# A change to a kernel

A Trainium2 kernel in Tile. Each change is traced through the code before it is run; then its result is given, and at the end why.

## The inputs

From the reference program:

~~~python
D_MODEL = 1024
BATCH = 1
SEQ = 256
DEPTH = 2
N_MIXERS = 2
N_POOL_GROUPS = 4
POOL_GROUP = D_MODEL // N_POOL_GROUPS
POOL_WINDOWS = (2, 4, 8, 16)
N_HEADS = 16
QK_NOPE = 64
QK_ROPE = 32
V_HEAD = 64
Q_LORA = D_MODEL // 4
KV_LORA = D_MODEL // 8
ROPE_THETA = 10000.0
D_FF = 11 * D_MODEL // 4
Q_BLOCK = 128
EPS = 1e-6
N_MOD = 9
N_POOL_LAYERS = (DEPTH + 1) // 2
N_MLA_LAYERS = DEPTH // 2
ATTN_SCALE = (QK_NOPE + QK_ROPE) ** -0.5
kernel_name = "hybrid_pool_mla_macaron_encoder"
_drawn_inputs = setup_inputs
def setup_inputs(seed: int = 0) -> dict:
    key = jax.random.key(seed)
    ks = jax.random.split(key, 20)
    n = jax.random.normal
    f32 = jnp.float32
    return {
        "x": n(ks[0], (BATCH, SEQ, D_MODEL), f32),
        "c": n(ks[1], (BATCH, D_MODEL), f32),
        "ada_w": n(ks[2], (DEPTH, D_MODEL, N_MOD * D_MODEL), f32) * (0.5 * D_MODEL ** -0.5),
        "ada_b": n(ks[3], (DEPTH, N_MOD * D_MODEL), f32) * 0.01,
        "norm_g": 1.0 + 0.05 * n(ks[4], (DEPTH, 6, D_MODEL), f32),
        "ffn_w_in": n(ks[5], (DEPTH, 2, D_MODEL, 2 * D_FF), f32) * D_MODEL ** -0.5,
        "ffn_w_out": n(ks[6], (DEPTH, 2, D_FF, D_MODEL), f32) * D_FF ** -0.5,
        "pool_w": n(ks[7], (N_POOL_LAYERS, N_POOL_GROUPS, POOL_GROUP, POOL_GROUP), f32) * POOL_GROUP ** -0.5,
        "pool_b": n(ks[8], (N_POOL_LAYERS, N_POOL_GROUPS, POOL_GROUP), f32) * 0.01,
        "pool_scale": 1.0 + 0.05 * n(ks[9], (N_POOL_LAYERS, D_MODEL), f32),
        "mla_w_in": n(ks[10], (N_MLA_LAYERS, D_MODEL, Q_LORA + KV_LORA + QK_ROPE), f32) * D_MODEL ** -0.5,
        "mla_q_norm": 1.0 + 0.05 * n(ks[11], (N_MLA_LAYERS, Q_LORA), f32),
        "mla_kv_norm": 1.0 + 0.05 * n(ks[12], (N_MLA_LAYERS, KV_LORA), f32),
        "mla_w_uq": n(ks[13], (N_MLA_LAYERS, Q_LORA, N_HEADS, QK_NOPE + QK_ROPE), f32) * Q_LORA ** -0.5,
        "mla_w_uk": n(ks[14], (N_MLA_LAYERS, KV_LORA, N_HEADS, QK_NOPE), f32) * KV_LORA ** -0.5,
        "mla_w_uv": n(ks[15], (N_MLA_LAYERS, KV_LORA, N_HEADS, V_HEAD), f32) * KV_LORA ** -0.5,
        "mla_w_o": n(ks[16], (N_MLA_LAYERS, N_HEADS * V_HEAD, D_MODEL), f32) * (N_HEADS * V_HEAD) ** -0.5,
    }
def setup_inputs(seed=0):
    import zlib
    import numpy as np
    out = dict(_drawn_inputs(seed))
    spreads = {}
    factors = {'pool_b': 4.215, 'mla_q_norm': 5.6}
    for name, (base, spread) in spreads.items():
        noise = np.random.default_rng([zlib.crc32(name.encode()), seed]).standard_normal(out[name].shape)
        drawn = base * np.exp(spread * noise) if base else spread * noise
        out[name] = __import__('jax').numpy.asarray(drawn.astype(out[name].dtype))
    for name, factor in factors.items():
        out[name] = (out[name] * factor).astype(out[name].dtype)
    return out
~~~

## The kernel

This version passes the check below. Parts that the changes do not touch are left out, as marked.

~~~python
import math
from contextlib import ExitStack
import numpy as np
import concourse.bass as bass
import concourse.tile as tile
from concourse import mybir
from concourse.masks import make_identity
from concourse._compat import with_exitstack
F32 = mybir.dt.float32
F32R = mybir.dt.float32r
AF = mybir.ActivationFunctionType
ALU = mybir.AluOpType
AX = mybir.AxisListType
P = 128
D = 1024
S = 256
NT = S // P
KD = D // P
# ... lines 19 to 56 left out
):
    nc = tc.nc
    PSUM = bass.MemoryType.PSUM
    cpool = ctx.enter_context(tc.tile_pool(name="const", bufs=1))
    hlp = ctx.enter_context(tc.tile_pool(name="hl", bufs=N_HL))
    rawp = ctx.enter_context(tc.tile_pool(name="raw", bufs=N_RAW))
    rowp = ctx.enter_context(tc.tile_pool(name="row", bufs=2))
    smallp = ctx.enter_context(tc.tile_pool(name="small", bufs=2))
    statp = ctx.enter_context(tc.tile_pool(name="stat", bufs=4))
    psum = ctx.enter_context(tc.tile_pool(name="psum", bufs=2, space=PSUM))
# ... lines 67 to 70 left out
    def tr_tile(name):
        return psum.tile([P, 512], F32, tag="tr", name=name)
    def acc_tile(t, name):
        return [psum.tile([P, 512], F32, tag=f"acc{t}{hf}", name=f"{name}_{hf}", bufs=1) for hf in range(2)]
    def hT_tile(t, part, name):
        return rowp.tile([P, KD, P], F32R, tag=f"hT{part}{t}", name=name, bufs=1)
# ... lines 77 to 80 left out
        nc.tensor.matmul(ps, lhsT=lh, rhs=rh, start=first, stop=False)
        nc.tensor.matmul(ps, lhsT=lh, rhs=rl, start=False, stop=False)
        nc.tensor.matmul(ps, lhsT=ll, rhs=rh, start=False, stop=last)
    def warm(n, tag, bufs):
        scratch = psum.tile([P, 512], F32, tag=tag, name="warm", bufs=bufs)
        def more(n):
            for _ in range(n):
                nc.tensor.matmul(scratch[:, 0:P], lhsT=ident, rhs=ident, start=True, stop=True)
        more(n)
        return more
    c_col = cpool.tile([P, KD], F32, name="c_col")
    nc.sync.dma_start(c_col, c_in.rearrange("o (p k) -> p (o k)", k=KD))
# ... lines 93 to 95 left out
    ident = cpool.tile([P, P], F32, name="ident")
    make_identity(nc, ident)
# ... lines 98 to 104 left out
    sc = cpool.tile([P, KD], F32, name="sc")
# ... lines 106 to 110 left out
    def load_columns(parts, base):
        rows = rowp.tile([P, 512], F32, tag="bc", name="rows", bufs=4)[:, :P]
        n = 0
        for ap in parts:
            r = ap.shape[0]
            nc.sync.dma_start(rows[n : n + r, :], ap)
            n += r
        def turn():
            ps = tr_tile("ps_cols")
            nc.tensor.transpose(ps[:, :n], rows[:n, :], ident[:n, :n])
# ... lines 121 to 133 left out
    class Bulk:
# ... lines 135 to 143 left out
        def index(self, key):
            return next((i for i, t in enumerate(self.tasks) if t[0] == key), -1)
# ... lines 146 to 216 left out
    def ada_vector(layer, m, finish, hold=None, prefetch=None):
        st = {}
        wv = ada_w[layer].rearrange("(p k) n -> p k n", k=KD)
# ... lines 220 to 233 left out
                    st["acc"] = rowp.tile([P, D], F32, tag="acc", name=f"aacc{layer}{m}", bufs=3)
# ... lines 235 to 244 left out
    def ada_half(layer, m, hf, accs, pieces=(1, 1)):
        st = {}
        wv = ada_w[layer].rearrange("(p k) n -> p k n", k=KD)
        c0 = m * D + hf * 512
        def load(q):
            def go():
                raw = raw_tile(f"adah{m}{hf}{q}")
                rv = raw.rearrange("p (k n) -> p k n", k=4)
                for k in range(0, 4, 4 // pieces[q]):
                    ks = slice(k, k + 4 // pieces[q])
# ... lines 255 to 261 left out
                    accs[m] = rowp.tile([P, D], F32, tag="acc", name=f"aacc{layer}{m}", bufs=3)
# ... lines 263 to 274 left out
    def finish_cols(layer, m, js=range(KD)):
        def go(acc, ps=None):
            ps = tr_tile(f"ps_mod{layer}{m}") if ps is None else ps
            j0, n = js[0], len(js)
            for j in js:
# ... lines 280 to 286 left out
            if (layer, m) not in mods:
                mods[layer, m] = cpool.tile([P, KD], F32, name=f"mod{layer}{m}")
            col = mods[layer, m][:, j0 : j0 + n]
            b = C_B + layer * 72 + m * KD + j0
            def after():
                nc.vector.tensor_add(col, ps[:, j0 : j0 + n], cols[:, b : b + n])
                if m % 3 == 1:
                    g = (layer * 6 + 2 * (m // 3)) * KD + j0
                    nc.vector.scalar_tensor_tensor(col, col, 1.0, cols[:, g : g + n], op0=ALU.add, op1=ALU.mult)
            return after
        return go
    def finish_turned(layer, m):
        def parts(acc):
            def part(hf):
                ps = tr_tile(f"ps_turn{layer}{m}{hf}")
                for j in range(4):
                    c0 = (hf * 4 + j) * P
                    nc.tensor.transpose(ps[:, j * P : (j + 1) * P], acc[:, c0 : c0 + P], ident)
                if hf == 0:
                    mods[layer, m] = cpool.tile([P, KD], F32, name=f"mod{layer}{m}")
                col = mods[layer, m]
                def after():
                    nc.vector.reduce_sum(col[:, hf * 4 : hf * 4 + 4], ps.rearrange("p (j q) -> p j q", j=4), axis=AX.X)
                    if hf == 1:
                        b = C_B + layer * 72 + m * KD
                        nc.vector.tensor_add(col, col, cols[:, b : b + KD])
                        if m % 3 == 1:
                            g = (layer * 6 + 2 * (m // 3)) * KD
                            nc.vector.scalar_tensor_tensor(
                                col, col, 1.0, cols[:, g : g + KD], op0=ALU.add, op1=ALU.mult
# ... lines 317 to 331 left out
    def gate(layer, sub, hold=None, in_parts=True):
        m = 3 * sub + 2
        rows = []
        def prefetch():
            for hf in range(2):
# ... lines 337 to 339 left out
                ):
                    r = rowp.tile([P, 512], F32, tag="bc", name="bc", bufs=4)
                    nc.sync.dma_start(r, ap.to_broadcast([P, 512]))
                    rows.append(r)
        def half(acc, dst, hf, ps, halves=None, staged=None):
            sl = slice(hf * 512, (hf + 1) * 512)
# ... lines 346 to 348 left out
            else:
                for i, part in enumerate(halves):
# ... lines 351 to 353 left out
            def after():
                nc.vector.tensor_add(dst[:, sl], ps if staged is None else dst[:, sl], rows[2 * hf])
                nc.vector.scalar_tensor_tensor(
                    dst[:, sl], dst[:, sl], 1.0, rows[2 * hf + 1], op0=ALU.add, op1=ALU.mult
# ... lines 358 to 362 left out
        def finish(acc, banks, staged=None):
# ... lines 364 to 383 left out
    def rstd(ss, k):
        ms = statp.tile([P, 1], F32, tag="ms", name="ms")
        nc.vector.scalar_tensor_tensor(ms, ss[:, 0:1], float(k * EPS), ss[:, 1:2], op0=ALU.add, op1=ALU.add)
        r = statp.tile([P, 1], F32, tag="r", name="r")
# ... lines 388 to 394 left out
    def post_sq(y, weight):
        ss = statp.tile([P, 2], F32, tag="ss", name="ss")
        for hf in range(2):
# ... lines 398 to 408 left out
    def post_add(t, y, norm, G, last=False):
        r, tmp, early = norm
        s2 = None if last else statp.tile([P, 2], F32, tag="ss", name="s2")
        for hf in range(2):
            sl = slice(hf * 512, (hf + 1) * 512)
# ... lines 414 to 432 left out
    def turn_half(t, hf, xr, ps=None):
        ps = tr_tile(f"ps_h{t}{hf}") if ps is None else ps
        for j in range(4):
            kk = hf * 4 + j
            nc.tensor.transpose(ps[:, j * P : (j + 1) * P], xr[:, kk * P : (kk + 1) * P], ident)
        return ps
    def mod_half(t, hf, ps, hT, layer, sub, on_act):
# ... lines 440 to 444 left out
        bsl = slice(hf * 4, hf * 4 + 4)
# ... lines 446 to 478 left out
    class FFN:
        def __init__(self, layer, fi):
            self.layer, self.fi = layer, fi
            self.wi, self.wo = {}, {}
# ... lines 483 to 504 left out
        def task_out(self, c):
            wo = ffn_w_out[self.layer, self.fi].rearrange("(a p) d -> p a d", p=P)
            st = []
            def load():
                raw = raw_tile(f"wo{c}")
                nc.sync.dma_start(raw.rearrange("p (a d) -> p a d", a=2), wo[:, 2 * c : 2 * c + 2, :])
                st.append(raw)
            def put(h, lo):
                self.wo[c] = (h.rearrange("p (a d) -> p a d", a=2), lo.rearrange("p (a d) -> p a d", a=2))
            return (("wo", self.layer, self.fi, c), load, *split_work(f"wo{c}", st, put))
        def plan(self, ada, first_chunk=0, extra_out=None, last=NCH - 1):
            ada = list(ada)
            slots = list(range(max(2, first_chunk - 1), last))
            per = {c: len(ada) * (i + 1) // len(slots) - len(ada) * i // len(slots) for i, c in enumerate(slots)}
# ... lines 519 to 538 left out
        def high_out(self, c):
            bulk.high(("wo", self.layer, self.fi, c))
        def need_out(self, c):
            bulk.until(("wo", self.layer, self.fi, c))
        def mm_in(self, ps, c, t, hT, ks):
            hh, hl = hT
            for k in ks:
                wh, wl = self.wi[c, k // 4]
                mm3(ps, hh[:, k, :], hl[:, k, :], wh[:, k % 4, :], wl[:, k % 4, :], k == 0, k == KD - 1)
# ... lines 548 to 553 left out
        def inn(self, c, t, hT, mid=nop):
            ps = psum.tile([P, 512], F32, tag="in", name=f"in{c}{t}")
            self.mm_in(ps, c, t, hT, range(4))
            mid()
            self.mm_in(ps, c, t, hT, range(4, KD))
            return ps
        def tr(self, c, t):
            g = self.st[c, t]
            ps = tr_tile(f"ps_g{c}{t}")
            for a in range(2):
                nc.tensor.transpose(ps[:, a * P : (a + 1) * P], g[:, a * P : (a + 1) * P], ident)
# ... lines 565 to 568 left out
        def outt(self, c, t, mid=nop):
# ... lines 570 to 573 left out
            wh, wl = self.wo[c]
            parts = [
                (lhs, rhs, a, hf, c == 0 and a == 0 and i == 0, c == NCH - 1 and a == 1 and i == 2)
                for a in range(2)
                for i, (lhs, rhs) in enumerate(((gh, wh), (gh, wl), (gl, wh)))
# ... lines 579 to 582 left out
            for i, (lhs, rhs, a, hf, f, l) in enumerate(parts):
                if i == 6:
                    mid()
                nc.tensor.matmul(
                    acc[hf], lhsT=lhs[:, a, :], rhs=rhs[:, a, hf * 512 : (hf + 1) * 512], start=f, stop=l
                )
        def head(self, hT0, chain1):
# ... lines 590 to 599 left out
            wo0 = ("wo", self.layer, self.fi, 0)
# ... lines 601 to 604 left out
            self.tr(0, 0)
# ... lines 606 to 609 left out
            ps = self.inn(0, 1, hT1, lambda: self.tr(1, 0))
            self.act(ps, 0, 1)
            self.outt(1, 0)
            self.tr(0, 1)
# ... lines 614 to 619 left out
        def head_first(self, hT, h0, halves):
            pss = {}
            for c in range(3):
                if c > 0:
                    a = acc_tile(c - 1, f"first{c}")
                for t in range(NT):
                    pss[c, t] = psum.tile([P, 512], F32, tag="in", name=f"in0{t}") if c == 0 else a[t]
# ... lines 627 to 634 left out
            def rest(c, t):
                if c == 0:
                    hh, hl = hT[t]
                    wh, wl = self.wi[0, 1]
                    for lh, w in ((hh, wh), (hl, wh), (hh, wl)):
                        for k in range(4, KD):
                            nc.tensor.matmul(
                                pss[c, t], lhsT=lh[:, k, :], rhs=w[:, k % 4, :], start=False,
                                stop=lh is hh and w is wl and k == KD - 1,
                            )
                else:
                    self.mm_in(pss[c, t], c, t, hT[t], range(4, KD))
# ... lines 647 to 654 left out
            self.tr(0, 0)
# ... lines 656 to 658 left out
            self.tr(0, 1)
            self.act(pss[1, 1], 1, 1)
            rest(2, 0)
            self.tr(1, 0)
# ... lines 663 to 665 left out
            self.tr(1, 1)
# ... lines 667 to 670 left out
            self.tr(2, 0)
# ... lines 672 to 675 left out
        def unit(self, c, t, hT):
# ... lines 677 to 685 left out
            self.tr(*self.pend_tr[0])
# ... lines 687 to 695 left out
        def tail(self, hT, post0, pre0, after, next_weights, nxt=None, between=nop, between2=(nop, nop), silu_done=nop):
# ... lines 697 to 704 left out
            self.tr(c10, 0)
# ... lines 706 to 710 left out
            self.tr(c9, 1)
# ... lines 712 to 720 left out
            def mid():
                self.tr(c10, 1)
# ... lines 723 to 730 left out
    def pool_task():
# ... lines 732 to 738 left out
        def put(h, lo):
            pool_st["w"] = (h.rearrange("p (k n) -> p k n", k=KD), lo.rearrange("p (k n) -> p k n", k=KD))
# ... lines 741 to 748 left out
    def pool_map(t, hT):
        hh, hl = hT
        wh, wl = pool_st["w"]
        z = pool_st["z"][:, t * D : (t + 1) * D]
        copies = []
        for hf in range(2):
            ps = psum.tile([P, 512], F32, tag="in", name=f"z{t}{hf}")
            for g in range(2):
                for a in range(2):
                    k = hf * 4 + g * 2 + a
                    mm3(
                        ps[:, g * GW : (g + 1) * GW], hh[:, k, :], hl[:, k, :], wh[:, k, :], wl[:, k, :],
                        a == 0, a == 1,
                    )
            sl = slice(hf * 512, (hf + 1) * 512)
# ... lines 764 to 766 left out
        acc = acc_tile(t, f"accp{t}")
        for hf in range(2):
# ... lines 769 to 776 left out
    def pool_mix(acc, t, tt, groups=range(NG)):
# ... lines 778 to 785 left out
    def pool_scale_rows(t, acc, halves=(0, 1)):
# ... lines 787 to 789 left out
        for hf in halves:
            sl = slice(hf * 512, (hf + 1) * 512)
            nc.vector.tensor_mul(y[:, sl], acc[hf], pool_st["bs"][:, D + hf * 512 : D + (hf + 1) * 512])
        return [y[:, 0:512], y[:, 512:1024]]
    mla = {}
    def mla_tasks():
# ... lines 796 to 804 left out
        for q in range(2):
            add(
# ... lines 807 to 811 left out
                lambda h, lo, q=q: mla.__setitem__(
# ... lines 813 to 822 left out
        add("mukv", fill_ukv, 2048, lambda h, lo: mla.__setitem__("ukv", (h, lo)))
        for q in range(2):
            add(
# ... lines 826 to 828 left out
                lambda h, lo, q=q: mla.__setitem__(("uq", q), (h, lo)),
            )
        wov = mla_w_o.rearrange("(j p) d -> p j d", p=P)
        for q in range(4):
            add(
# ... lines 834 to 838 left out
                lambda h, lo, q=q: mla.__setitem__(
                    ("wo", q), (h.rearrange("p (j d) -> p j d", j=2), lo.rearrange("p (j d) -> p j d", j=2))
                ),
            )
    def mla_consts():
        mla["ktab"] = cpool.tile([P, NT, 64], F32, name="ktabs")
        nc.sync.dma_start(mla["ktab"], ktab)
    def mla_query_consts():
        mla["qtab"] = [smallp.tile([P, S], F32, tag="sil", name=f"qtab{a}") for a in range(2)]
        for a in range(2):
            nc.sync.dma_start(mla["qtab"][a], qtab[:, a, :])
    def mla_latents(t, hT, mid=nop):
        hh, hl = hT
        ps = psum.tile([P, 512], F32, tag="in", name=f"lat{t}")
        for k in range(KD):
            if k == 4:
                mid()
            wh, wl = mla["win", k // 4]
            mm3(ps[:, :WIN_COLS], hh[:, k, :], hl[:, k, :], wh[:, k % 4, :], wl[:, k % 4, :], k == 0, k == KD - 1)
        return ps
    def mla_latents_sq(t, ps):
        junk = rowp.tile([P, 512], mybir.dt.bfloat16, tag="junk", name="junk", bufs=1)
        ss = statp.tile([P, 2], F32, tag="ss", name="ss")
# ... lines 862 to 864 left out
        kr = statp.tile([P, 64], F32, tag="kr", name="kr", bufs=2)
        nc.vector.tensor_mul(kr, ps[:, QL + KVL : WIN_COLS], mla["ktab"][:, t, :])
# ... lines 867 to 872 left out
    def mla_latents_norm(t, ps, ss, cn):
        ms = statp.tile([P, 2], F32, tag="ms2", name="ms2")
        nc.vector.tensor_scalar(ms, ss, EPS, None, op0=ALU.add)
        r = statp.tile([P, 2], F32, tag="r2", name="r2")
# ... lines 877 to 881 left out
    def mla_latT(t, cn):
        if t == 0:
            lats = [rowp.tile([P, D], F32R, tag="acc", name=f"latT{i}", bufs=3) for i in range(2)]
            mla["latT"] = lats
        lq, lk = mla["latT"]
        ts = slice(t * P, (t + 1) * P)
# ... lines 888 to 892 left out
        for j in (2, 3, 0, 1):
            nc.tensor.transpose(pt[:, j * P : (j + 1) * P], cn[:, j * P : (j + 1) * P], ident)
# ... lines 895 to 900 left out
        split(ckh[:, ts], ckl[:, ts], cs[:, 2 * P : 3 * P])
        split(krh[:, ts], krl[:, ts], pt[:, 3 * P :])
        split(cqh[:, :, ts], cql[:, :, ts], cs[:, : 2 * P].rearrange("p (k q) -> p k q", k=2))
        mla.update(cq=(cqh, cql), ck=(ckh, ckl), kr=(krh, krl))
    def mla_values(t):
        ckh, ckl = mla["ck"]
        uh, ul = mla["ukv"]
        ts = slice(t * P, (t + 1) * P)
        v = rowp.tile([P, D], F32, tag=f"hTH{t}", name=f"v{t}", bufs=1)
        mla["v", t] = v
        copies = []
        pss = acc_tile(1, f"v{t}")
        for hf in range(2):
            sl = slice(hf * 512, (hf + 1) * 512)
            wsl = slice(1024 + hf * 512, 1024 + (hf + 1) * 512)
            ps = pss[hf]
            mm3(ps, ckh[:, ts], ckl[:, ts], uh[:, wsl], ul[:, wsl], True, True)
# ... lines 918 to 920 left out
    def preload(func):
        t = statp.tile([P, 1], F32, tag="preload", name="preload")
        nc.scalar.activation(t, mhalf, func)
    def mla_heads(during_act, during):
        cqh, cql = mla["cq"]
        ckh, ckl = mla["ck"]
        uh, ul = mla["ukv"]
        kt = [
            rowp.tile([P, KD, P], F32R, tag=f"hTL{s}", name=f"kT{s}", bufs=1)
# ... lines 930 to 933 left out
        def rotary_keys(s):
            for x, kr_x in enumerate(mla["kr"]):
                nc.vector.tensor_copy(kt[s][64:128, 0, x, :], kr_x[64:128, :].bitcast(F32))
                nc.scalar.copy(kt[s][0:64, 1, x, :], kr_x[0:64, :].bitcast(F32))
        oTh = hl_tile("oTH").rearrange("p (j q) -> p j q", j=KD)
        oTl = hl_tile("oTL").rearrange("p (j q) -> p j q", j=KD)
        mla["o"] = (oTh, oTl)
# ... lines 941 to 947 left out
        def pe_k(h):
            pr = h // 2
            ps = tr_tile(f"ps_k{pr}")
            wsl = slice(pr * P, (pr + 1) * P)
            mm3(ps[:, :S], uh[:, wsl], ul[:, wsl], ckh, ckl, True, True)
            st["k", pr] = ps
        def k_high(h):
            pr, s = h // 2, (h // 2) % 2
            for o in range(2):
                b = slice(o * 64, o * 64 + 64)
                nc.scalar.copy(kt[s][b, o, 0, :], st["k", pr][b, :S])
        def k_low(h):
            pr, s = h // 2, (h // 2) % 2
            ps = st.pop(("k", pr))
            for o in range(2):
                b = slice(o * 64, o * 64 + 64)
                nc.vector.tensor_sub(kt[s][b, o, 1, :], ps[b, :S], kt[s][b, o, 0, :].bitcast(F32))
        def pe_q(h):
            ps = tr_tile(f"ps_q{h}")
            wsl = slice(h * P, (h + 1) * P)
            for k in range(2):
                wh, wl = mla["uq", k]
                mm3(ps[:, :S], wh[:, wsl], wl[:, wsl], cqh[:, k, :], cql[:, k, :], k == 0, k == 1)
            st["q", h] = ps
        def q_mod(h):
            qm = smallp.tile([P, S], F32, tag="g", name=f"qm{h}")
            nc.vector.tensor_mul(qm, st["q", h][:, :S], mla["qtab"][h % 2])
# ... lines 975 to 983 left out
        def pe_s(h):
            s = (h // 2) % 2
            qh, ql = st.pop(("q", h))
            ps = psum.tile([P, 512], F32, tag="in", name=f"s{h}")
            for t in range(NT):
                ts = slice(t * P, (t + 1) * P)
                mm3(
                    ps[:, t * S : (t + 1) * S], qh[:, ts], ql[:, ts], kt[s][:, h % 2, 0, :], kt[s][:, h % 2, 1, :],
                    True, True,
                )
            st["s", h] = ps
        def s_max(h):
            nm = statp.tile([P, 2], F32, tag="nm", name=f"nm{h}")
            nc.vector.reduce_max(nm, st["s", h].rearrange("p (t k) -> p t k", t=2), axis=AX.X, negate=True)
            st["nm", h] = nm
        def s_exp(h):
            ps, nm = st.pop(("s", h)), st.pop(("nm", h))
            p = rowp.tile([P, 512], F32, tag="hs", name=f"p{h}", bufs=4)
            sm = statp.tile([P, 2], F32, tag="sm", name=f"sm{h}")
            for t in range(NT):
                nc.scalar.activation(
                    p[:, t * S : (t + 1) * S], ps[:, t * S : (t + 1) * S], AF.Exp, bias=nm[:, t : t + 1],
                    accum_out=sm[:, t : t + 1],
                )
            st["p", h] = (p, sm)
        def p_norm(h):
            p, sm = st["p", h]
            rs = statp.tile([P, 2], F32, tag="rs", name=f"rs{h}")
            nc.vector.reciprocal(rs, sm)
            nc.gpsimd.tensor_scalar(p[:, 0:S], p[:, 0:S], rs[:, 0:1], None, op0=ALU.mult)
            nc.vector.tensor_scalar(p[:, S : 2 * S], p[:, S : 2 * S], rs[:, 1:2], None, op0=ALU.mult)
            st["p", h] = p
        def pe_pt(h):
            p = st.pop(("p", h))
            ps = att(0, h) if h < LATE else tr_tile(f"pt{h}")
            pv = ps.rearrange("p (k q) -> p k q", k=2)
            for kk in range(2):
                for t in range(NT):
                    nc.tensor.transpose(
                        pv[:, kk, t * P : (t + 1) * P], p[:, t * S + kk * P : t * S + (kk + 1) * P], ident
                    )
            st["pt", h] = ps
        def pt_copy(h):
            if h % 2 == 0:
                st["pT", h // 2] = rowp.tile([P, 2, 2, S], F32, tag="xr", name=f"pT{h // 2}")
            nc.scalar.copy(st["pT", h // 2][:, h % 2], st.pop(("pt", h)).rearrange("p (k q) -> p k q", k=2))
        def pe_pv(h):
            pr = h // 2
            pT = st.pop(("pT", pr))
            ps = (att(1, pr) if h < LATE + 1 else psum.tile([P, 512], F32, tag="in", name=f"pv{h}"))[:, 0:S]
            for kk in range(2):
                for o in range(2):
                    nc.tensor.matmul(
                        ps[o * 64 : o * 64 + 64, :],
                        lhsT=mla["v", kk][:, pr * P + o * 64 : pr * P + o * 64 + 64],
                        rhs=pT[:, o, kk, :],
                        start=kk == 0,
                        stop=kk == 1,
                    )
            st["o", pr] = ps
        def o_high(h):
            nc.scalar.copy(oTh[:, h // 2, :], st["o", h // 2])
        def o_low(h):
            nc.vector.tensor_sub(oTl[:, h // 2, :], st.pop(("o", h // 2)), oTh[:, h // 2, :].bitcast(F32))
        def on(i, lag, f):
            if 0 <= i - lag < HEADS:
                f(i - lag)
        even = lambda f: (lambda h: f(h) if h % 2 == 0 else None)
        odd = lambda f: (lambda h: f(h) if h % 2 == 1 else None)
        for i in range(HEADS + 7):
            on(i, 5, pt_copy)
            on(i, 6, odd(o_high))
            on(i, 2, pe_s)
            on(i, 0, even(pe_k))
            on(i, 0, pe_q)
            on(i, 2, s_max)
            on(i, 1, q_low)
            on(i, 3, p_norm)
            on(i, 0, even(k_high))
            on(i, 0, q_mod)
            on(i, 4, pe_pt)
            if i < 2:
                rotary_keys(i)
            during_act(i)
            on(i, 5, odd(pe_pv))
            on(i, 2, s_exp)
            on(i, 6, odd(o_low))
            during(i)
            on(i, 0, q_high)
            on(i, 0, even(k_low))
# ... lines 1074 to 1094 stand in the diff
    with_load = lambda t, f: (t[0], lambda: (t[1](), f()), *t[2:])
    first[1] = with_load(first[1], lambda: load_x(0))
    first[2] = with_load(first[2], lambda: load_x(1))
    h01, h11 = ada_half(0, 0, 1, accs), ada_half(0, 1, 1, accs, (1, 2))
    first += [f0.task_in_whole(0, 0), h01[0], f0.task_in(1, 0), h01[1], *h11, f0.task_in_whole(2, 0)]
    ss1 = shift_scale(0, 1)
    first += [f0.task_in(0, 1), ss1[0], f0.task_in(1, 1), ss1[1], f0.task_in(2, 1), f0.task_out(0)]
    first += [ss1[2], f0.task_out(1), ss1[3], f0.task_in(3, 0), f0.task_in(3, 1)]
    for t_ in first:
        bulk.add(*t_)
    ss2 = shift_scale(0, 2, (6, 7))
    f0.plan(ss1[4:] + gate(0, 0, in_parts=False) + ss2[:4] + gate(0, 1, hold="pool") + ss2[4:6], first_chunk=4, extra_out=2)
    pool_task()
    for t_ in ss2[6:]:
        bulk.add(*t_)
    f2.plan(gate(0, 2) + shift_scale(1, 0) + shift_scale(1, 1))
    f3.plan(gate(1, 0) + shift_scale(1, 2, (6, 7)) + gate(1, 1, hold="mla"))
    mla_tasks()
    f5.plan(gate(1, 2), last=NCH - 3)
    def first_rstd(t):
        s2 = statp.tile([P, 2], F32, tag="ss", name="s2")
        for hf in range(2):
            sumsq_half(s2, xt[t][:, hf * 512 : (hf + 1) * 512], hf, 1.0 / 32.0)
        return s2
    def chain1_of(y, weight, G, layer, sub, ss=None):
        def gen():
            r = post_norm(1, y, weight, G, ss=ss)
            yield
            s2 = post_add(1, y, r, G)
            yield
            xr = pre_xr(1, s2)
            yield
            yield pre(1, xr, layer, sub, banks=acc_tile(1, "ps_h1"))
        return gen
    def ffn(f, hT0, chain1, layer, sub, nlayer, nsub, next_weights, nxt=None, silu_done=nop):
        hT1 = f.head(hT0, chain1)
        f.body(2, [hT0, hT1])
        return ffn_tail(f, [hT0, hT1], layer, sub, nlayer, nsub, next_weights, nxt, silu_done=silu_done)
    def ffn_tail(f, hT, layer, sub, nlayer, nsub, next_weights, nxt=None, between=nop, between2=(nop, nop), silu_done=nop):
        G = lambda: mods[layer, 3 * sub + 2]
        return f.tail(
            hT,
            lambda acc: post(0, acc, 0.5, G()),
            lambda xr: pre(0, xr, nlayer, nsub),
            lambda s2: pre_xr(0, s2),
            next_weights,
            nxt,
            between,
            between2,
            silu_done,
        )
    bulk.until(("adah", 0, 0, 1))
    turn_g()
    turn_b()
    bulk.finish_pe()
    s20 = first_rstd(0)
    xr0 = pre_xr(0, s20)
    bulk.until(("adah", 1, 0, 0))
    bulk.finish()
    s21 = first_rstd(1)
    xr1 = pre_xr(1, s21)
    hT = [new_hT(0), new_hT(1)]
    turned = [turn_half(0, 0, xr0)]
    warm(6, "acc11", 1)
    turned += [turn_half(1, 0, xr1, psum.tile([P, 512], F32, tag="acc10", name="ps_h10", bufs=1))]
    warm(4, "acc11", 1)
    bulk.until(("adah", 1, 0, 1))
    bulk.finish()
    parts = [mod_half(t, 0, ps, hT[t], 0, 0, t == 1) for t, ps in enumerate(turned)]
    def first_halves():
        bulk.until(("adah", 0, 1, 0))
        yield
        for high, low, _ in parts:
            high()
            low()
        bulk.until(("wi", 0, 0, 1, 0))
        yield
        bulk.until(("adah", 0, 1, 1))
        bulk.finish()
        late = [turn_half(0, 1, xr0)]
# ... lines 1175 to 1180 left out
        late = [mod_half(t, 1, ps, hT[t], 0, 0, t == 0) for t, ps in enumerate(late)]
# ... lines 1182 to 1211 left out
    rows_of_gate = held["pool"]([psum.tile([P, 512], F32, tag="in", name=f"ps_row{hf}") for hf in range(2)])
# ... lines 1213 to 1232 left out
    more = warm(0, "in", 2)
    after = [reduce_held(0, 6)]
# ... lines 1235 to 1238 left out
    r = post_norm(0, y0, 1.0, mods[0, 5], (0,))
    s2 = post_add(0, y0, r, mods[0, 5])
    y1 = pool_scale_rows(1, accp1, (0,))
    xr = pre_xr(0, s2)
    pool_scale_rows(1, accp1, (1,))
    ss = post_sq(y1, 1.0)
    for f in after:
        f()
    hT0 = pre(0, xr, 0, 2)
    more(6)
    def next_f3():
        f3.need_in(0, 1)
    hT0 = ffn(f2, hT0, chain1_of(y1, 1.0, mods[0, 5], 0, 2, ss), 0, 2, 1, 0, next_f3, ("wi", 1, 0, 1, 0))
    def next_mla():
        bulk.until(("mwi1",))
        mla_consts()
    hT0 = ffn(f3, hT0, chain1_of(f2.acc[1], 0.5, mods[0, 8], 1, 0), 1, 0, 1, 1, next_mla, silu_done=lambda: preload(AF.Exp))
    acc1 = f3.acc[1]
    lat0 = mla_latents(0, hT0)
    after = [reduce_held(1, 7, psum.tile([P, 512], F32, tag="acc00", name="ps_mod17", bufs=1))]
    mla_query_consts()
    r = post_norm(1, acc1, 0.5, mods[1, 2])
    bulk.high(("mukv",))
    s2 = post_add(1, acc1, r, mods[1, 2])
    bulk.low_part(("mukv",), 1024, 2048, False)
    xr = pre_xr(1, s2)
    ss0, cn0 = mla_latents_sq(0, lat0)
    scale0 = mla_latents_norm(0, lat0, ss0, cn0)
    hT1 = pre(1, xr, 1, 1)
    bulk.high_part(("muq0",), 0, 1024)
    scale0()
    bulk.low_part(("muq0",), 0, 1024, False)
    bulk.high_part(("muq1",), 0, 1024)
    bulk.high_part(("muq0",), 1024, 2048)
    def latents_ready():
        mla_latT(0, cn0)
        bulk.high_part(("muq1",), 1024, 2048)
        bulk.low_part(("mukv",), 0, 1024, True)
    after += [reduce_held(1, 6, psum.tile([P, 512], F32, tag="acc01", name="ps_mod16", bufs=1))]
    for f in after:
        f()
    warm(2, "acc10", 1)
    lat1 = mla_latents(1, hT1, latents_ready)
    copies = mla_values(0)
    stage = []
    rows_of_gate = held["mla"](acc_tile(0, "gate_rows"), stage)
    more = warm(0, "in", 2)
    ss1, cn1 = mla_latents_sq(1, lat1)
    scale1 = mla_latents_norm(1, lat1, ss1, cn1)
    for f in copies:
        f()
    scale1()
    for f in stage:
        f()
    bulk.low_part(("muq1",), 0, 1024, False)
    mla_latT(1, cn1)
    more(4)
    out_acc = {}
    def during_act(i):
        if 6 <= i < 14:
            n, piece = divmod(i - 6, 4)
            bulk.high_part((f"mwo{n}",), piece * 512, piece * 512 + 512)
    def during(i):
        if i == 1:
            out_acc["v"] = mla_values(1)
        elif i == 2:
            for f in out_acc.pop("v"):
                f()
        elif i in (4, 5):
            bulk.low_part((f"muq{i - 4}",), 1024, 2048, True)
        elif 7 <= i < 15:
            m, last = divmod(i - 7, 4)
            bulk.low_part((f"mwo{m}",), last * 512, last * 512 + 512, last == 3, nc.gpsimd)
        elif i == HEADS + 2:
            out_acc[0] = acc_tile(0, "accm0")
            mla_out(0, out_acc[0], range(0, 4))
            bulk.until(("mwo2",))
            rows_of_gate([0])
        elif i == HEADS + 3:
            bulk.until(("mwo3",))
            rows_of_gate([1])
            f5.high_in(0, 0)
        elif i == HEADS + 5:
            mla_out(0, out_acc[0], range(4, 7))
            preload(AF.Silu)
    mla_heads(during_act, during)
    acc0 = out_acc[0]
    mla_out(0, acc0, range(7, 8))
    f5.need_in(0, 0)
    r = post_norm(0, acc0, 1.0, mods[1, 5])
    s2 = post_add(0, acc0, r, mods[1, 5])
    acc1 = acc_tile(1, "accm1")
    mla_out(1, acc1, range(0, 6))
    f5.high_in(0, 1)
    xr = pre_xr(0, s2)
    f5.need_in(0, 1)
    f5.high_in(1, 0)
    hT0 = pre(0, xr, 1, 2)
    mla_out(1, acc1, range(6, 8))
    hT1 = f5.head(hT0, chain1_of(acc1, 1.0, mods[1, 5], 1, 2))
    f5.body(2, [hT0, hT1])
    f5.tail([hT0, hT1], lambda acc: post(0, acc, 0.5, mods[1, 8], True), nop, nop, nop)
    post(1, f5.acc[1], 0.5, mods[1, 8], True)
def _shape_constants():
    f = np.float32
    t = np.arange(S)
    mix = np.zeros((S, NG, S), f)
    for g, w in enumerate((2, 4, 8, 16)):
        hi = np.clip(t + w // 2, 0, S)
        lo = np.clip(t - w // 2, 0, S)
        inside = (t[:, None] >= lo[None, :]) & (t[:, None] < hi[None, :])
        mix[:, g, :] = inside / (hi - lo)[None, :].astype(f) - np.eye(S, dtype=f)
    inv = (1.0 / (10000.0 ** (np.arange(0, 32, 2, dtype=f) / f(32)))).astype(f)
    ang = np.arange(S, dtype=f)[:, None] * inv[None, :]
    cos, sin = np.cos(ang).astype(f), np.sin(ang).astype(f)
    ktab = np.concatenate([cos, cos, -sin, sin], axis=1).reshape(NT, P, 64).transpose(1, 0, 2)
    rope = np.concatenate([cos, cos, -sin, sin], axis=1).T
    one = np.ones((64, S), f)
    scale = f(96.0**-0.5)
    qtab = np.stack([np.concatenate([one, rope]), np.concatenate([rope, one])], axis=1) * scale
    return (
        np.ascontiguousarray(mix.reshape(S, NG * S)),
        np.ascontiguousarray(qtab.astype(f)),
        np.ascontiguousarray(ktab),
    )
_INS = [
    "x", "c", "ada_w", "ada_b", "norm_g", "ffn_w_in", "ffn_w_out", "pool_w", "pool_b", "pool_scale",
    "mla_w_in", "mla_q_norm", "mla_kv_norm", "mla_w_uq", "mla_w_uk", "mla_w_uv", "mla_w_o",
    "mix", "qtab", "ktab",
]
def kernel(**inputs):
    import concourse.bacc as _bacc
    import concourse.tile as _tile
    from concourse.bass_utils import run_bass_kernel_spmd as _run
    host = {k: np.asarray(v) for k, v in inputs.items()}
    host["mix"], host["qtab"], host["ktab"] = _shape_constants()
    wi = host["mla_w_in"][0]
    host["mla_w_in"] = np.concatenate([wi, wi[:, 400:416], wi[:, 384:400]], axis=1)
    uq = host["mla_w_uq"][0]
    nope, rope = uq[:, :, :64], np.concatenate([uq[:, :, 64:], uq[:, :, 80:], uq[:, :, 64:80]], axis=2)
    even = np.concatenate([nope, rope], axis=2)
    odd = np.concatenate([rope, nope], axis=2)
    even[:, 1::2] = odd[:, 1::2]
    host["mla_w_uq"] = even.reshape(QL, HEADS * P)
    host["mla_w_uk"] = host["mla_w_uk"][0].reshape(KVL, D)
    host["mla_w_uv"] = host["mla_w_uv"][0].reshape(KVL, D)
    host["mla_w_o"] = host["mla_w_o"][0]
    nc = _bacc.Bacc("TRN2", target_bir_lowering=False, num_devices=1)
    arrays, args = {}, []
    for name in _INS:
        a = np.ascontiguousarray(host[name])
        arrays[f"in_{name}_dram"] = a
        args.append(
            nc.dram_tensor(f"in_{name}_dram", a.shape, mybir.dt.from_np(a.dtype), kind="ExternalInput").ap()
        )
    args.append(nc.dram_tensor("out_0_dram", (1, S, D), F32, kind="ExternalOutput").ap())
    with _tile.TileContext(nc) as tc, tc.manual_schedule():
        kernel_body(tc, *args)
    r = _run(nc, [arrays], core_ids=[0])
    return r.results[0]["out_0_dram"]
~~~

## The check

Each version is built for the chip and then run in the instruction-level simulator with its race detector on. The run must end, and the outputs must be finite and agree with the reference within bounds. A version can fail by a data race, a semaphore race, a deadlock, NaN or inf, wrong values, a read of memory that it has not written, or a refusal by the build. The simulator fills memory that was never written with NaN and refuses most reads of bytes that still belong to an earlier tile. Tile gives a tile its slot at its first write; tiles of one tag take their slots in the order in which the code first writes them, while other ready work may be reordered; a deadlock over slots is found when the kernel is built. The race detector takes semaphore waits and drains, with what follows from them, as order. Queue order serves between TensorE's matmuls and transposes, except in the row-tile case below; on another engine it does not order a compute instruction's write after an earlier compute instruction's read, whatever the distance. It also counts as data races, when nothing orders them, two engines on one PSUM bank and 32-partition quadrant, reads included; two matmuls from different row tiles of one tiling mode into one bank and quadrant; and two Pool instructions in which different Q7 cores both read or both write the same 16 partitions, the cores being counted from each operand's start partition. A wait on an engine's compute instruction covers its earlier compute instructions. Most reads of SBUF or PSUM bytes last written under another tensor's name are refused, padding included.

## Change 1, to the kernel above

~~~diff
--- before.py
+++ after.py
@@ -1074,21 +1074,22 @@
     def mla_out(t, acc, js):
         oTh, oTl = mla["o"]
         ts = slice(t * P, (t + 1) * P)
-        for j in js:
-            wh, wl = mla["wo", j // 2]
-            for lhs, rhs, f, l in (
-                (oTh, wh, j == 0, False),
-                (oTh, wl, False, False),
-                (oTl, wh, False, j == KD - 1),
-            ):
-                for hf in range(2):
-                    nc.tensor.matmul(
-                        acc[hf],
-                        lhsT=lhs[:, j, ts],
-                        rhs=rhs[:, j % 2, hf * 512 : (hf + 1) * 512],
-                        start=f,
-                        stop=l,
-                    )
+        for flip in range(2):
+            if flip:
+                warm(1, "in", 2)
+            for j in js:
+                wh, wl = mla["wo", j // 2]
+                for i, (lhs, rhs) in enumerate(((oTh, wh), (oTh, wl), (oTl, wh))):
+                    for o in range(2):
+                        hf = o ^ flip
+                        rows = slice(o * 64, o * 64 + 64)
+                        nc.tensor.matmul(
+                            acc[hf],
+                            lhsT=lhs[rows, j, ts],
+                            rhs=rhs[rows, j % 2, hf * 512 : (hf + 1) * 512],
+                            start=j == 0 and i == 0 and flip == 0,
+                            stop=j == KD - 1 and i == 2 and flip == 1,
+                        )
     f0, f2, f3, f5 = FFN(0, 0), FFN(0, 1), FFN(1, 0), FFN(1, 1)
     accs = {}
     first = ada_half(0, 0, 0, accs) + ada_half(0, 1, 0, accs, (1, 2))
~~~

### Trace

1. There is one hunk, in `mla_out`.
 - The K=128 contraction per `j` is cut into two K=64 halves, `rows = slice(o * 64, o * 64 + 64)`, on both `lhsT` and `rhs`.
 - The bank becomes `hf = o ^ flip`, with `flip` as an outer loop over the whole of `js`.
 - `warm(1, "in", 2)` between the flips allocates one more PSUM tile of tag `in` (two slots) and issues one fp32 128-row matmul into it.
 - `start` and `stop` now depend on `flip`. The banks touched are `acc[0]`, `acc[1]` and one `in` slot.

2. Is the arithmetic complete? With `flip` 0, rows 0-63 go to `acc[0]` with columns 0-511, and rows 64-127 go to `acc[1]` with columns 512-1023. With `flip` 1, rows 0-63 go to `acc[1]` and rows 64-127 go to `acc[0]`. The rhs columns follow `hf`, so each bank receives both halves of K for each of the three products of every `j`. The sum is the same as before.

3. Are the accumulate flags right? `start` is true only for `j == 0 and i == 0 and flip == 0`. That happens at `o` 0 for `acc[0]` and at `o` 1 for `acc[1]`, which is one start per bank. The output spans 128 partitions and 512 columns, so this clears the whole bank and sets all its bits. Every later write adds, including those of `range(4, 7)` and `range(7, 8)`. `stop` falls on `j` 7, `i` 2, `flip` 1, once per bank and last. This closes.

4. Are the operands legal? Both operands of a matmul begin at the same partition, 0 or 64, and the output begins at partition 0 with 512 fp32 columns, one bank. The Trainium skill allows tile rows starting at 0/32/64/96 when they match the operands' start partitions. Nothing printed is refused.

5. Who writes the operand bytes? `oTh[:, h // 2, :]` is written by `o_high` and `oTl` by `o_low`, both over all 128 partitions. The `wo` parts come through `bulk` as before. The new slices are subsets of what the old code read, under the same names. No unwritten read appears.

6. Can the added `in` tile deadlock? At i = HEADS+2 = 18, earlier `in` tiles include s15, written by `pe_s(15)` at i = 17, with its readers `s_max` and `s_exp` also at i = 17. If `pv13` is in `in`, it is written at i = 18 and read by `o_high` and `o_low` at i = 19. The warm tile at 18 therefore needs the slot before `pv13`, whose readers are already issued. `pv15` is written at i = 20 and read by `o_high(15)` and `o_low(15)` at i = 21, both ahead of `during(21)`. The scratch tiles have no reader, so TensorE alone releases them. No wait in this chain points forward. `LATE` stands in a part left out, but it cannot turn these readers into later ones.

7. Is one flip pass clean by itself? Adjacent matmuls use row tile 0 into one bank and row tile 64 into the other, as in j=0: (rows 0, `acc[0]`), (rows 64, `acc[1]`). Two row tiles never share a bank inside a pass. This closes.

8. Is the change of flip ordered? The last matmul of flip 0 is row tile 64 into `acc[1]`, and the first of flip 1 is row tile 0 into `acc[1]`. Between them stands `nc.tensor.matmul(scratch[:, 0:P], lhsT=ident, rhs=ident, ...)`, which uses all 128 rows and so is not another row tile of the 64-row mode. Queue order then holds from flip 0 to the warm matmul and from the warm matmul to flip 1. The line `warm(1, "in", 2)` closes this point within one call.

9. Is the boundary between two calls on the same accumulator ordered? A call ends in flip 1 and the next begins in flip 0, with the warm matmul only inside a call. The end of a call is (rows 0, `acc[1]`), (rows 64, `acc[0]`). The start of the next is (rows 0, `acc[0]`), (rows 64, `acc[1]`). A full-row instruction has to come from the surrounding code.

10. First boundary for t = 0: `mla_out(0, out_acc[0], range(0, 4))` at i = 18, then `range(4, 7)` at i = HEADS+5 = 21. In between, `on(i, 4, pe_pt)` at i = 19 issues `pe_pt(15)`, full 128-row transposes, and i = 20 issues `pe_pv(15)`, whose operands span 128 rows. That boundary is closed by those instructions.

11. Second boundary for t = 0: `range(4, 7)` at i = 21, then `mla_out(0, acc0, range(7, 8))` after `mla_heads`.
 - After the call at 21 come `preload(AF.Silu)`, which is ScalarE only, and then `on(21, 0, ...)`, out of range since HEADS is 16.
 - The last trip is i = 22. Lag 6 gives h = 16, out of range, and smaller lags give larger h, so none of `pe_s`, `pe_k`, `pe_q`, `pe_pt`, `pe_pv` runs.
 - `during_act(22)` and `during(22)` match no branch.
 - The lines after the loop are `acc0 = out_acc[0]` and then the call itself. `f5.need_in(0, 0)` comes only after it.
 - So on TensorE, the matmul j=6, i=2, o=1, flip=1 (rows 64-127 into `acc[0]`) is followed directly by j=7, i=0, o=0, flip=0 (rows 0-63 into `acc[0]`). The next pair repeats this in `acc[1]`: the earlier row tile 0 against the new row tile 64.

12. Does some semaphore wait order that pair? The j=7 matmuls read `oTh[:, 7]` and `oTl[:, 7]`, so they wait on `o_high(15)` on ScalarE and `o_low(15)` on VectorE. Both are issued at i = 21 before `during(21)` and depend on `pe_pv(15)` of i = 20, not on the call's matmuls. The `preload` issued later reads `mhalf` and waits for no matmul. The weights of `j` 7 were readied by `bulk.until(("mwo3",))` at i = 19. None of these waits covers the completion of the j=6 matmuls. Tile gives two TensorE instructions queue order only, which does not serve across row tiles.

13. What follows on the chip and in the check? The Trainium skill's PSUM page says different row tiles may not access one bank at the same time and that software must synchronize them; two such writes into one bank and quadrant raise the collision error. The outputs cover all four quadrants, so the overlap is complete. The check counts this as a data race.

14. Remaining boundary, t = 1: between `mla_out(1, acc1, range(0, 6))` and `range(6, 8)` stands `hT0 = pre(0, xr, 1, 2)`, which should turn the half rows with full transposes through `turn_half`, though its body is left out. After the last t = 0 call, t = 1 begins in other banks. Neither place adds a nearer fault.

15. The values, flags, operand starts and slots all hold. The fault lies at the join of `range(4, 7)` with `range(7, 8)`, where no full-row matmul and no wait stands between row tile 64 and row tile 0 in `acc[0]`. It follows from program order alone, so it should be met on every run. The forecast is a data race, a PSUM bank conflict between row tiles.

Verdict before the run: it fails with a data race (chance of passing: 8 in 100).

### Result

The version failed with a data race.

~~~text
PsumBankConflict: PSUM bank conflict (core 0): PE WRITE(accm0_1_6004) and the earlier PE WRITE(accm0_1_6004) both use PSUM bank 7, partitions 0-31, and nothing orders them: the earlier instruction is PE instruction #3163 and engine PE is only synchronized with PE instructions through #3131. PSUM collision: two Tensor Engine matmuls from different row tiles (stationary operands at SBUF partitions 64 and 0, tiling mode 64x128) write the same PSUM bank quadrant (partitions 0-127 and 0-127) without ordering. The PE array runs different row tiles of one tiling mode concurrently; on trn2 this is NRT error 1004 (PSUM_COLLISION) at 4 or more fp32 columns per matmul and silently wrong sums at 1-2 columns.
Prior Instruction I-6028 :  PE Matmult out=[dt.float32@accm0_1_6004_set:[[512, 128], [1, 512]]] in=[dt.float32r@mwo1H_5698_set+132608:[[2048, 64], [1, 512]], dt.float32r@oTL_5280_set+131840:[[2048, 64], [1, 128]]] start_tensor_calc=False stop_tensor_calc=False tile_size=(64, 128) tile_position=(64, 0) 
Current Instruction I-6031 :  PE Matmult out=[dt.float32@accm0_1_6004_set:[[512, 128], [1, 512]]] in=[dt.float32r@mwo0H_5517_set+512:[[2048, 64], [1, 512]], dt.float32r@oTH_5279_set:[[2048, 64], [1, 128]]] start_tensor_calc=False stop_tensor_calc=False tile_size=(64, 128) tile_position=(0, 0) 
~~~

## Trying a fix

The message names `accm0_1`, bank 7. The prior PE write, I-6028, has row tile 64: offset 131840 in `oTL` is 64*2048 + 3*256, so it is `j` 3, `i` 2, `o` 1, flip 0. The current one, I-6031, reads `oTH` and `mwo0H` at partition 0: `j` 0, `i` 0, `o` 0, flip 1. This is the flip change in `range(0, 4)`, which step 8 closed by queue order through `warm(1, "in", 2)`. PE is synchronized only through #3131, while the prior write is #3163, so that line supplies no order. `hf = o ^ flip` makes the crossing. Steps 11 and 12 show it again between calls. A repair can be another engine's wait in the same bank, or an explicit drain, at every flip and at each continued call that is not ordered already. A VectorE read of each accumulator binds both sides.

~~~diff
--- before.py
+++ after.py
@@ -1076,6 +1076,8 @@
         ts = slice(t * P, (t + 1) * P)
         for flip in range(2):
-            if flip:
-                warm(1, "in", 2)
+            if flip or js[0] > 0:
+                for hf in range(2):
+                    fence = statp.tile([P, 1], F32, tag="preload", name="fence")
+                    nc.vector.tensor_copy(fence, acc[hf][:, 0:1])
             for j in js:
                 wh, wl = mla["wo", j // 2]
~~~

Each VectorE copy must wait for the earlier matmuls in its bank, and the next matmul there must wait for the copy, so both row tiles are ordered at flips and at joins. The first pass skips the copy, so nothing unwritten is read. The fence reuses a one-column tag without readers and adds no space. All matmuls it waits for stand earlier. The remaining risk is a simulator objection to reading an open accumulation group, which the hardware allows when synchronized. Chance of passing: 84 in 100.

The patched version stopped with an error in the simulator.

~~~text
RuntimeError: Attempt to read from psum tensor accm0_0_6003 but that data is in the middle of an accumulation group. 
~~~

### A second try, on top of the first

The run does not refute the first cause, since no row-tile conflict is reported, but the patch fell short in the bank it chose to read. The new message refuses the read of `accm0_0_6003` "in the middle of an accumulation group". The copy `nc.vector.tensor_copy(fence, acc[hf][:, 0:1])` reads it after the flip 0 pass of `range(0, 4)`, whereas `stop` is true only at `j` 7, `i` 2, flip 1. So the wait, if it comes through a read of PSUM, must read where the group is closed. A full-row matmul with `start` and `stop` into an `in` tile, a VectorE read of it and a second matmul over the read bytes supply this. VectorE's wait covers the earlier matmuls in the TensorE queue, and the second matmul waits for VectorE before the next pass. Joins that are not ordered already need the same.

~~~diff
--- before.py
+++ after.py
@@ -1077,7 +1077,9 @@
         for flip in range(2):
             if flip or js[0] > 0:
-                for hf in range(2):
-                    fence = statp.tile([P, 1], F32, tag="preload", name="fence")
-                    nc.vector.tensor_copy(fence, acc[hf][:, 0:1])
+                bridge = psum.tile([P, 512], F32, tag="in", name="bridge")
+                nc.tensor.matmul(bridge[:, 0:P], lhsT=ident, rhs=ident, start=True, stop=True)
+                fence = statp.tile([P, 1], F32, tag="preload", name="fence")
+                nc.vector.tensor_copy(fence, bridge[:, 0:1])
+                nc.tensor.matmul(bridge[:, 0:P], lhsT=ident, rhs=ident, start=True, stop=True)
             for j in js:
                 wh, wl = mla["wo", j // 2]
~~~

The second matmul overwrites bytes that VectorE reads, so TensorE must wait for VectorE, which waited behind the previous pass. No open group is read. A continued call takes two `in` tiles, one at its join and one at its flip. At i = 21 the readers of a possible `pv15` are already issued, so the slots close. The main risk is the order of TensorE work: the next pass is tied to the second matmul by queue position only, which `manual_schedule` likely keeps. Chance of passing: 86 in 100.

The patched version passed the check.

The passing run bears out that the bridges at flips and continued calls give enough order; the patched version was not run on a chip. It cures the fault and keeps the row-tile split. Where `range(4, 7)` begins it adds order already present through `pe_pv(15)`. The first try's "in the same bank" is not needed: the passing bridge uses another bank.

## Why change 1 failed

By the check's statement, queue order does not serve across row tiles, and the runs bear out that a full-row matmul between is not enough. Before the change each matmul in `mla_out` used all 128 rows, so no row tiles met there.

The first try's failure has its own rule: the simulator refuses a read of an open accumulation group.

The Trainium skill leaves synchronization of row tiles sharing a bank to software. Whether the full-row matmul would keep them apart on a chip is not settled.

The trace in hindsight. The class was forecast rightly but at another place: the reported pair is at the flip change, which step 8 cleared.

Step 8 is false: "Queue order then holds from flip 0 to the warm matmul and from the warm matmul to flip 1"; the checker does not take that as order. Step 15 is false where it places the fault "at the join of `range(4, 7)` with `range(7, 8)`"; the first reported pair is inside `range(0, 4)`.

Step 9 asked for a full-row instruction where a wait or an explicit drain is needed. Step 10's boundary does close, through `pe_pv(15)` waiting on `pt_copy(15)`, which waits on `pe_pt(15)`.

Steps 11 and 12 found a second unordered seam. The first run stopped before it, so it was never reported; the patched version has a bridge there. Step 14 rested on left-out `pre`, so whether the bridge at the start of `range(6, 8)` is needed is not shown.

To carry over. When K is split into row tiles that revisit one PSUM bank, look at each change of row tile for a semaphore wait or drain that puts the later tile's write after the earlier tile's last one, such as a TensorE wait on another engine's instruction that itself waited, directly or through others, for a matmul at or after that write; a full-row matmul alone is not accepted as order. If that instruction reads PSUM, let it read where the accumulation group is closed, since the simulator refuses a read of an open one.
